# A change to a kernel

A Trainium2 kernel in Tile. Each change is traced through the code before it is run; then its result is given, and at the end why.

## The inputs

From the reference program:

~~~python
D_MODEL = 1024
BATCH = 1
SEQ = 1024
DEPTH = 1
DEC_BATCH = 8
DEC_SEQ = 4
PAST_LEN = 2048
PAGE_SIZE = 128
N_HEADS = 8
QK_NOPE = 64
QK_ROPE = 32
QK_HEAD = QK_NOPE + QK_ROPE
V_HEAD = 64
Q_LORA = 384
KV_LORA = 256
ROPE_THETA = 10000.0
Q_BLOCK = 128
D_CONV = D_MODEL // 2
CONV_WIDTH = 31
D_FF = -(-8 * D_MODEL // (3 * 256)) * 256
D_IN = 2 * D_CONV + Q_LORA + KV_LORA + QK_ROPE + 2 * D_MODEL
EPS = 1e-6
kernel_name = "conformer_conv_mla_gated_hybrid_step"
_drawn_inputs = setup_inputs
def setup_inputs(seed: int = 0) -> dict:
    key = jax.random.key(seed)
    ks = jax.random.split(key, 32)
    n_pages = PAST_LEN // PAGE_SIZE
    n_used = DEC_BATCH * n_pages
    n_phys = n_used + n_used // 4
    f32 = jnp.float32
    def w(k, shape, fan_in):
        return jax.random.normal(k, shape, f32) * (fan_in ** -0.5)
    def gain(k, shape):
        return 1.0 + 0.05 * jax.random.normal(k, shape, f32)
    page_table = jax.random.permutation(ks[5], n_phys)[:n_used].reshape(DEC_BATCH, n_pages).astype(jnp.int32)
    return {
        "x_prompt": jax.random.normal(ks[0], (BATCH, SEQ, D_MODEL), f32),
        "x_sample": jax.random.normal(ks[1], (DEC_BATCH, DEC_SEQ, D_MODEL), f32),
        "cache_kv_latent": jax.random.normal(ks[2], (DEPTH, n_phys, PAGE_SIZE, KV_LORA), f32),
        "cache_k_rope": jax.random.normal(ks[3], (DEPTH, n_phys, PAGE_SIZE, QK_ROPE), f32),
        "state_conv": 0.5 * jax.random.normal(ks[4], (DEPTH, DEC_BATCH, CONV_WIDTH - 1, D_CONV), f32),
        "page_table": page_table,
        "norm_mix_g": gain(ks[6], (DEPTH, D_MODEL)),
        "w_in": w(ks[7], (DEPTH, D_MODEL, D_IN), D_MODEL),
        "q_a_norm_g": gain(ks[8], (DEPTH, Q_LORA)),
        "w_uq": w(ks[9], (DEPTH, Q_LORA, N_HEADS * QK_HEAD), Q_LORA),
        "kv_a_norm_g": gain(ks[10], (DEPTH, KV_LORA)),
        "w_uk": w(ks[11], (DEPTH, KV_LORA, N_HEADS, QK_NOPE), KV_LORA),
        "w_uv": w(ks[12], (DEPTH, KV_LORA, N_HEADS, V_HEAD), KV_LORA),
        "q_norm_g": gain(ks[13], (DEPTH, QK_NOPE + QK_ROPE // 2)),
        "k_norm_g": gain(ks[14], (DEPTH, QK_NOPE + QK_ROPE // 2)),
        "w_o_mla": w(ks[15], (DEPTH, N_HEADS * V_HEAD, D_MODEL), N_HEADS * V_HEAD),
        "conv_w": w(ks[16], (DEPTH, CONV_WIDTH, D_CONV), CONV_WIDTH),
        "conv_b": 0.02 * jax.random.normal(ks[17], (DEPTH, D_CONV), f32),
        "conv_ln_g": gain(ks[18], (DEPTH, D_CONV)),
        "conv_ln_b": 0.02 * jax.random.normal(ks[19], (DEPTH, D_CONV), f32),
        "w_conv_out": w(ks[20], (DEPTH, D_CONV, D_MODEL), D_CONV),
        "w_out": w(ks[21], (DEPTH, D_MODEL, D_MODEL), D_MODEL),
        "norm_ffn_g": gain(ks[22], (DEPTH, D_MODEL)),
        "w_gate": w(ks[23], (DEPTH, D_MODEL, D_FF), D_MODEL),
        "w_up": w(ks[24], (DEPTH, D_MODEL, D_FF), D_MODEL),
        "w_down": w(ks[25], (DEPTH, D_FF, D_MODEL), D_FF),
    }
def setup_inputs(seed=0):
    import zlib
    import numpy as np
    out = dict(_drawn_inputs(seed))
    spreads = {}
    factors = {'cache_kv_latent': 2.683,
     'cache_k_rope': 5.086,
     'q_a_norm_g': 8.0,
     'q_norm_g': 8.0,
     'k_norm_g': 8.0,
     'conv_b': 4.168,
     'conv_ln_g': 2.938,
     'conv_ln_b': 8.0}
    for name, (base, spread) in spreads.items():
        noise = np.random.default_rng([zlib.crc32(name.encode()), seed]).standard_normal(out[name].shape)
        drawn = base * np.exp(spread * noise) if base else spread * noise
        out[name] = __import__('jax').numpy.asarray(drawn.astype(out[name].dtype))
    for name, factor in factors.items():
        out[name] = (out[name] * factor).astype(out[name].dtype)
    return out
~~~

## The kernel

This version passes the check below. Parts that the changes do not touch are left out, as marked.

~~~python
import math
from contextlib import ExitStack
import numpy as np
import concourse.bass as bass
import concourse.tile as tile
from concourse import bass_isa, mybir
from concourse.masks import make_identity
F32 = mybir.dt.float32
F32R = mybir.dt.float32r
I32 = mybir.dt.int32
AF = mybir.ActivationFunctionType
ALU = mybir.AluOpType
# ... lines 13 to 17 left out
NP_ = 1024
# ... lines 19 to 23 left out
H = 8
DN, DR, DH, DV = 64, 32, 96, 64
QL, KL = 384, 256
# ... lines 27 to 34 left out
def f(ap):
    return ap.bitcast(F32)
def build(tc, a, o, upto="Z", dbg=None):
    nc = tc.nc
    live = []
    V, S, G, TE, SP = nc.vector, nc.scalar, nc.gpsimd, nc.tensor, nc.sync
# ... lines 41 to 60 left out
    def split(hi, lo, src, eng=None):
        S.copy(hi, src)
        (eng or V).tensor_tensor(out=lo, in0=src, in1=f(hi), op=ALU.subtract)
    def rsqrt(r, v, t):
        V.tensor_scalar(out=r.bitcast(I32), in0=v.bitcast(I32), scalar1=-0.5, scalar2=1597463007.0, op0=ALU.mult, op1=ALU.add)
        for _ in range(3):
            V.scalar_tensor_tensor(out=t, in0=r, scalar=-0.5, in1=r, op0=ALU.mult, op1=ALU.mult)
            V.tensor_tensor(t, t, v, ALU.mult)
            V.scalar_tensor_tensor(out=r, in0=t, scalar=1.5, in1=r, op0=ALU.add, op1=ALU.mult)
            yield
# ... lines 71 to 79 left out
    csT = cp.tile([P, 2, NS], F32, name="csT")
# ... lines 81 to 136 left out
        G.tensor_tensor(out=st[:n, 2:3], in0=st[:n, 1:2], in1=nhalf[:n, 0:1], op=ALU.pow)
# ... lines 138 to 158 left out
        G.tensor_tensor(out=st2[:n, 4:6], in0=st2[:n, 2:4], in1=nhalf[:n, 0:2], op=ALU.pow)
# ... lines 160 to 164 left out
        G.tensor_tensor(out=pr[:n, 1, :], in0=pr[:n, 0, :], in1=cc[:n, i, :], op=ALU.mult)
        G.tensor_tensor(out=pr[:n, 2, 0:16], in0=pr[:n, 0, 16:32], in1=ss[:n, i, 0:16], op=ALU.mult)
        G.tensor_tensor(out=pr[:n, 2, 16:32], in0=pr[:n, 0, 0:16], in1=ss[:n, i, 16:32], op=ALU.mult)
        G.tensor_tensor(out=pe_all[:n, i, :], in0=pr[:n, 1, :], in1=pr[:n, 2, :], op=ALU.add)
# ... lines 169 to 176 left out
    def back(i):
# ... lines 178 to 186 left out
        if i == 8:
            S.copy(csT, p2[:, 0:2, :n])
    pw = psa.tile([P, 4, P], F32, tag="u", name="pw", bufs=2)
    for _ in range(20):
# ... lines 191 to 334 left out
    def adv(k):
        for _ in range(k):
# ... lines 337 to 352 left out
    def ln_b(q):
        cs = slice(q * CH, (q + 1) * CH)
        V.tensor_tensor(y[:, :, cs], y[:, :, cs], lnp[q][:, :CH].unsqueeze(1).to_broadcast([P, 4, CH]), ALU.subtract)
# ... lines 356 to 367 left out
        G.tensor_tensor(out=st[:, 1], in0=st[:, 0], in1=nhalf[:SUB, 0:4], op=ALU.pow)
        lnp[q] = pb.tile([SUB, 4, P], F32, tag="lnrb", name="lnrb", bufs=1)
        V.tensor_copy(lnp[q], st[:, 1].unsqueeze(2).to_broadcast([SUB, 4, P]))
    def ln_c(q):
        cs = slice(q * CH, (q + 1) * CH)
        pr = psb.tile([P, 512], F32, tag="s", name="ps", bufs=8)
        for j in range(4):
            TE.transpose(pr[:, j * SUB:(j + 1) * SUB], lnp[q][:, j], ident[:SUB, :SUB])
        V.tensor_tensor(y[:, :, cs], y[:, :, cs], pr[:, :CH].unsqueeze(1).to_broadcast([P, 4, CH]), ALU.mult)
        for c2 in range(2):
            sz = pb.tile([P, 2, CH], F32, tag="up", name="sz", bufs=2)
            for c in (2 * c2, 2 * c2 + 1):
                g_, b_ = gsm[:, 4 + c:5 + c], gsm[:, 8 + c:9 + c]
                S.activation(sz[:, c % 2], y[:, c, cs], AF.Sigmoid, scale=g_, bias=b_)
                V.tensor_scalar(out=y[:, c, cs], in0=y[:, c, cs], scalar1=g_, scalar2=b_, op0=ALU.mult, op1=ALU.add)
            ys = y[:, 2 * c2:2 * c2 + 2, cs]
            V.tensor_tensor(ys, ys, sz, ALU.mult)
            split(cvh[:, 2 * c2:2 * c2 + 2, cs], cvl[:, 2 * c2:2 * c2 + 2, cs], ys)
    gates = iter(range(1, 16))
    def g(k=0, then=None):
        gate(next(gates), then)
        adv(k)
    glu(0)
    glu(1)
    adv(27)
    g(9)
    glu(2)
    adv(18)
    g(9)
    g(9)
    glu(3)
    adv(18)
    for _ in range(6):
        g(9)
    adv(1000)
    for q in range(NCH):
        ln_a(q)
    g()
    g()
    def mean(q):
        ln_mm(q)
        ln_b(q)
    def var(q):
        ln_var(q)
        if q:
            ln_c(q - 1)
    g(then=mean)
    g(then=var)
    g(then=lambda q: q == 0 and ln_c(2))
    w_c = [wload(wp, a["w_conv_out"][0, :, 0:2 * P], 4, 2 * P)]
    g()
    psb.release()
    pb.release()
    hp.release()
    usp.release()
    if stop("B"):
        return
    fpre = pool("fpre", side="right")
    qab = fpre.tile([P, 512], F32, tag="f0", name="qab").rearrange("p (k h q) -> p k h q", k=2, h=H)
    qpe = fpre.tile([P, 264], F32, tag="f1", name="qpe")[:, 0:256].rearrange("p (h q) -> p h q", h=H)
    sN = fpre.tile([P, 264], F32, tag="f2", name="sN")[:NS, 0:256].rearrange("p (b h t) -> p b h t", b=NB, h=H)
    idx = fpre.tile([P, NB], I32, name="idx")
    idx2 = fpre.tile([P, 2, NB], I32, name="idx2")
    qkv = pool("qkv", side="right")
# ... lines 432 to 438 stand in the diff
        wl = dp.tile([P, kb, n], F32R, name=name + "l")
        for k in range(kb):
            m = n if n <= 512 else n // 2
            for c0 in range(0, n, m):
                wr = dq.tile([P, 512], F32, tag="wnr", name="wnr", bufs=2)
                SP.dma_start(wr[:, :m], src[k * P:(k + 1) * P, c0:c0 + m])
                split(wh[:, k, c0:c0 + m], wl[:, k, c0:c0 + m], wr[:, :m], G)
        return wh, wl
    def ck(i):
        t = vhl[:, 4 + i // 2].rearrange("p h a d -> p (h a d)")[:, i % 2 * 512:(i % 2 + 1) * 512]
        return t.rearrange("p (a k q) -> p a k q", a=2, k=2)
    def d_splitk(i):
        split(ck(i)[:, 0], ck(i)[:, 1], cT[:, 3:5, i * P:(i + 1) * P])
    cqs = {}
    def d_splitq(i):
        n, t0 = tok(i), i * P
        ch = dq.tile([P, 3, P], F32R, tag="ch", name="ch", bufs=3)
        cl = dq.tile([P, 3, P], F32R, tag="cl", name="cl", bufs=3)
        split(ch[:, :, :n], cl[:, :, :n], cT[:, 0:3, t0:t0 + n])
        cqs[i] = (ch, cl)
    psc = pool("psc", space=PSUM)
    sgs = []
    corder = [(2 * m2 + e, q) for m2 in range(4) for q in range(NCH) for e in range(2)]
    def c_in():
        m, q = corder[len(sgs)]
        sgs.append(kn[:, len(sgs) % 8].rearrange("p h d -> p (h d)")[:, :CH])
        SP.dma_start(sgs[-1], sg_d[m, :, q * CH:(q + 1) * CH])
    for _ in range(4):
        c_in()
    for m2 in range(4):
        if m2 < 3:
            w_c.append(wload(wp, a["w_conv_out"][0, :, (m2 + 1) * 2 * P:(m2 + 2) * 2 * P], 4, 2 * P, G))
        if m2 == 1:
            wuq = wnat(dq, a["w_uq"][0], 3, H * DH, "wuq")
        if m2 == 2:
            wuk = wnat(dq, a["w_uk"][0].rearrange("c h d -> c (h d)"), 2, H * DN, "wuk")
            gq = dq.tile([P, DH], F32, name="gq")
            gk = dq.tile([P, DH], F32, name="gk")
            for gt, nm in ((gq, "q_norm_g"), (gk, "k_norm_g")):
                SP.dma_start(gt[:, 0:80], a[nm][0].partition_broadcast(P))
                SP.dma_start(gt[:, 80:96], a[nm][0, 64:80].partition_broadcast(P))
            V.scalar_tensor_tensor(out=gq, in0=gq, scalar=-SCALE, in1=gk, op0=ALU.mult, op1=ALU.mult)
            d_splitq(8)
            d_splitq(0)
        if m2 == 3:
            for i in range(4):
                d_splitk(i)
            d_splitq(1)
            for i in range(4, 8):
                d_splitk(i)
        for n_ in range(6 * m2, 6 * m2 + 6):
            m, q = corder[n_]
            pq = tmm1(psc, w_c[m2], 4, m % 2 * P, cvh, cvl, q)
            sg = sgs[n_]
            V.tensor_tensor(sg, pq[:, :CH], sg, ALU.mult)
            if len(sgs) < 8 * NCH:
                c_in()
            SP.dma_start(m1_d[m, :, q * CH:(q + 1) * CH], sg)
    psc.release()
    cvp.release()
    wp.release()
    if stop("C"):
        return
    pd_ = pool("pd", side="right")
    psd = pool("psd", space=PSUM)
    wuv = wnat(pd_, a["w_uv"][0].rearrange("c h d -> c (h d)"), 2, H * DV, "wuv")
    pe2 = pd_.tile([P, NT], F32, name="pe2")
    pes = pd_.tile([P, NT, DR], F32, name="pes")
    S.activation(pes, pe_all, AF.Square)
    V.tensor_reduce(pe2, pes, AX.X, ALU.add)
    qs = pd_.tile([NS, H, DH], F32, name="qs")
    wukr = pd_.tile([P, 2, 512], F32, name="wukr")
    SP.dma_start(wukr, a["w_uk"][0].rearrange("(k p) h d -> p k (h d)", p=P))
    pts = pd_.tile([P, NB], I32, name="pts")
    for pg in range(NPG):
        SP.dma_start(pts[8 * pg:8 * pg + 8, :], a["page_table"][:, pg].partition_broadcast(8))
    sub = pd_.tile([P, NB], I32, name="sub")
    G.iota(sub, pattern=[[0, NB]], base=0, channel_multiplier=1)
    V.tensor_single_scalar(sub, sub, 7, op=ALU.bitwise_and)
    V.scalar_tensor_tensor(out=idx, in0=pts, scalar=8.0, in1=sub, op0=ALU.mult, op1=ALU.add)
    V.tensor_scalar(out=idx2[:, 0], in0=idx, scalar1=2.0, scalar2=None, op0=ALU.mult)
    V.tensor_scalar(out=idx2[:, 1], in0=idx, scalar1=2.0, scalar2=1.0, op0=ALU.mult, op1=ALU.add)
    pks, sts = {}, {}
    def d_qk(i):
        n = tok(i)
        ch, cl = cqs[i]
        if i == 8 or i % 2 == 0:
            sts[i // 2] = pd_.tile([P, 3, 2, 2, H], F32, tag="std", name="std", bufs=3)
        st, z = sts[i // 2], i % 2
        if i < 8:
            pk = pks[i] = psd.tile([P, 512], F32, tag="s", name="pk", bufs=4)
            mm3(pk[:n], range(2), lambda k: (ck(i)[:, 0, k], ck(i)[:, 1, k]),
                lambda k: (wuk[0][:, k, :], wuk[1][:, k, :]))
            sk = pd_.tile([P, H, DH], F32, tag="sqd", name="skd", bufs=3)
            S.activation(sk[:, :, 0:DN], pk.rearrange("p (h d) -> p h d", h=H), AF.Square)
            S.copy(kn[:, i, :, 0:DN], pk.rearrange("p (h d) -> p h d", h=H))
            V.tensor_reduce(st[:, 0, 1, z], sk[:, :, 0:DN], AX.X, ALU.add)
            V.tensor_scalar(out=st[:, 0, 1, z], in0=st[:, 0, 1, z], scalar1=pe2[:, i:i + 1], scalar2=None, op0=ALU.add)
            if i > 5:
                G.tensor_copy(kn[:, i, :, DN:], pe_all[:, i, :].unsqueeze(1).to_broadcast([P, H, DR]))
        pq = psd.tile([P, 2, 512], F32, tag="d", name="pq", bufs=2)
        for bk in range(2):
            mm3(pq[:n, bk, :384], range(3), lambda k: (ch[:, k, :n], cl[:, k, :n]),
                lambda k: (wuq[0][:, k, bk * 384:(bk + 1) * 384], wuq[1][:, k, bk * 384:(bk + 1) * 384]))
        qt = qn[:, i] if i < 8 else qs
        sq = pd_.tile([P, H, DH], F32, tag="sqd", name="sqd", bufs=3)
        S.activation(sq[:n].rearrange("p (b h) d -> p b (h d)", b=2), pq[:n, :, :384], AF.Square)
        S.copy(qt[:n].rearrange("p (b h) d -> p b (h d)", b=2), pq[:n, :, :384])
        V.tensor_reduce(st[:n, 0, 0, z], sq[:n], AX.X, ALU.add)
        r1 = pd_.tile([P, 2, H, DR], F32, tag="r1", name="r1", bufs=2)
        G.tensor_tensor(out=r1[:n, 0], in0=qt[:n, :, DN:], in1=cc[:n, i, :].unsqueeze(1).to_broadcast([n, H, DR]), op=ALU.mult)
        G.tensor_tensor(out=r1[:n, 1, :, 0:16], in0=qt[:n, :, DN + 16:], in1=ss[:n, i, 0:16].unsqueeze(1).to_broadcast([n, H, 16]), op=ALU.mult)
        G.tensor_tensor(out=r1[:n, 1, :, 16:32], in0=qt[:n, :, DN:DN + 16], in1=ss[:n, i, 16:32].unsqueeze(1).to_broadcast([n, H, 16]), op=ALU.mult)
        G.tensor_tensor(out=qt[:n, :, DN:], in0=r1[:n, 0], in1=r1[:n, 1], op=ALU.add)
    def d_stats(j):
# ... lines 554 to 561 stand in the diff
        r = [sts[i // 2][:n, 2, w, i % 2] for w in range(2)]
        qt = qn[:, i] if i < 8 else qs
        V.tensor_tensor(qt[:n], qt[:n], r[0].unsqueeze(2).to_broadcast([n, H, DH]), ALU.mult)
        if i == 8:
            V.tensor_tensor(qs, qs, gq[:n].unsqueeze(1).to_broadcast([n, H, DH]), ALU.mult)
            return
        G.tensor_tensor(out=kn[:, i, :, 0:DN], in0=kn[:, i, :, 0:DN],
                        in1=r[1].unsqueeze(2).to_broadcast([P, H, DN]), op=ALU.mult)
        G.tensor_tensor(out=kn[:, i, :, DN:], in0=pe_all[:, i, :].unsqueeze(1).to_broadcast([P, H, DR]),
                        in1=r[1].unsqueeze(2).to_broadcast([P, H, DR]), op=ALU.mult)
    def d_v(i):
        pvv = psd.tile([P, 512], F32, tag="s", name="pvv", bufs=4)
        mm3(pvv, range(2), lambda k: (ck(i)[:, 0, k], ck(i)[:, 1, k]), lambda k: (wuv[0][:, k, :], wuv[1][:, k, :]))
        split(vhl[:, i, :, 0, :], vhl[:, i, :, 1, :], pvv.rearrange("p (h d) -> p h d", h=H))
    def s_prep():
        qsn = pd_.tile([NS, H, DN], F32, name="qsn")
        G.tensor_copy(qsn, qs[:, :, 0:DN])
        qrp = pd_.tile([NS, H, 4, DR], F32, name="qrp")
        V.tensor_copy(qrp, qs[:, :, DN:].unsqueeze(2).to_broadcast([NS, H, 4, DR]))
        wukT = pd_.tile([P, 4, KL], F32, name="wukT")
        yield
        for p in range(4):
            pt = psd.tile([P, 512], F32, tag="s", name="ptw", bufs=4)
            for k in range(2):
                TE.transpose(pt[:, k * P:(k + 1) * P], wukr[:, k, p * P:(p + 1) * P], ident)
            S.copy(wukT[:, p], pt[:, 0:KL])
        qsT = pd_.tile([P, 4, 2, NS], F32, name="qsT")
        G.memset(qsT, 0.0)
        yield
        pt = psd.tile([P, 512], F32, tag="s", name="ptq", bufs=4)
        for p in range(4):
            TE.transpose(pt[:, p * NS:(p + 1) * NS], qsn[:, 2 * p:2 * p + 2, :].rearrange("p h d -> p (h d)"), ident[:NS, :NS])
        for e in range(2):
            ps4 = pt[e * DN:(e + 1) * DN, 0:P].rearrange("p (c q) -> p c q", c=4)
            S.copy(qsT[e * DN:(e + 1) * DN, :, e, :], ps4)
        pq = psd.tile([P, 512], F32, tag="s", name="pqp", bufs=4)
        for h in range(H):
            TE.transpose(pq[:, h * NS:(h + 1) * NS], qrp[:, h].rearrange("p j r -> p (j r)"), ident[:NS, :NS])
        V.tensor_copy(qpe, pq[:, 0:256].rearrange("p (h q) -> p h q", h=H))
        yield
        pq = psd.tile([P, 512], F32, tag="s", name="pqa", bufs=4)
        for k in range(2):
            for p in range(4):
                TE.matmul(pq[:, k * 256 + p * 64:k * 256 + (p + 1) * 64], wukT[:, p, k * P:(k + 1) * P],
                          qsT[:, p].rearrange("p e q -> p (e q)"), start=True, stop=True)
        V.tensor_copy(qab.rearrange("p k h q -> p (k h q)"), pq)
        yield
        peTn = pd_.tile([DR, NS], F32, name="peTn")
        pt = psd.tile([P, 512], F32, tag="s", name="ptn", bufs=4)
        TE.transpose(pt[:DR, :NS], pe_all[:NS, 8, :], ident[:NS, :NS])
        S.copy(peTn, pt[:DR, :NS])
        mN = pd_.tile([NS, NS], F32, name="mN")
        G.memset(mN, 0.0)
        G.affine_select(out=mN, in_=mN, compare_op=ALU.is_ge, fill=-BIG, base=0, pattern=[[1, NS]], channel_multiplier=-1)
        G.affine_select(out=mN.rearrange("p (b t) -> p b t", b=NB), in_=mN.rearrange("p (b t) -> p b t", b=NB),
                        compare_op=ALU.is_ge, fill=-BIG, base=0, pattern=[[-4, NB], [0, TN]], channel_multiplier=1)
        yield
        pkn = psd.tile([P, 2, 512], F32, tag="d", name="pkn", bufs=2)
        for k in range(2):
            TE.matmul(pkn[:NS, 0, :], csT[:, k, :], wukr[:, k, :], start=(k == 0), stop=(k == 1))
        for k in range(2):
            TE.matmul(pkn[:NS, 1, :256], csT[:, k, :], qab[:, k].rearrange("p h q -> p (h q)"), start=(k == 0), stop=False)
        TE.matmul(pkn[:NS, 1, :256], peTn, qpe[:DR].rearrange("p h q -> p (h q)"), start=False, stop=True)
        sqn = pd_.tile([NS, H, DN], F32, name="sqn")
        S.activation(sqn, pkn[:NS, 0, :].rearrange("p (h d) -> p h d", h=H), AF.Square)
        sn = pd_.tile([NS, 4, H], F32, name="sn")
        V.tensor_reduce(sn[:, 0], sqn, AX.X, ALU.add)
        pen2 = pd_.tile([NS, DR], F32, name="pen2")
        pen1 = pd_.tile([NS, 1], F32, name="pen1")
        S.activation(pen2, pe_all[:NS, 8, :], AF.Square, accum_out=pen1)
        V.tensor_scalar(out=sn[:, 1], in0=sn[:, 0], scalar1=pen1, scalar2=1.0 / DH, op0=ALU.add, op1=ALU.mult)
        V.tensor_scalar(out=sn[:, 1], in0=sn[:, 1], scalar1=EPS, scalar2=None, op0=ALU.add)
        G.tensor_tensor(out=sn[:, 2], in0=sn[:, 1], in1=nhalf[:NS, 0:H], op=ALU.pow)
        sN1 = pd_.tile([NS, H, NS], F32, name="sN1")
        V.tensor_tensor(sN1, pkn[:NS, 1, :256].rearrange("p (h q) -> p h q", h=H), sn[:, 2].unsqueeze(2).to_broadcast([NS, H, NS]), ALU.mult)
        V.tensor_tensor(sN1, mN.unsqueeze(1).to_broadcast([NS, H, NS]), sN1, ALU.subtract)
        V.tensor_copy(sN.rearrange("p b h t -> p h b t"), sN1.rearrange("p h (b t) -> p h b t", b=NB))
    sp = s_prep()
    S.activation(pd_.tile([P, 1], F32, name="exp0"), nhalf[:, 0:1], AF.Exp)
    d_qk(8)
    d_stats(4)
    for i in range(8):
        if i > 0 and i + 1 < 8:
            d_splitq(i + 1)
        d_qk(i)
        if i == 0:
            d_post(8)
            next(sp)
        elif i % 2:
            d_stats(i // 2)
        else:
            d_post(i - 2)
            d_post(i - 1)
        if i > 1:
            d_v(i - 2)
            next(sp, None)
        if i == 3:
            pgq = psd.tile([P, 512], F32, tag="s", name="pgq", bufs=4)
            TE.transpose(pgq[:DH, 0:P], gq, ident)
            S.copy(gqT, pgq[:DH, 0:1])
    next(sp, None)
    d_v(6)
    d_v(7)
    psd.release()
    pd_.release()
    dq.release()
    ctp.release()
    if stop("D"):
        return
    atp = pool("atp")
    att = atp.tile([P, 4, NP_], F32, name="att")
    pfx = pool("pfx")
    craw0 = pfx.tile([P, 8, KL], F32, name="craw0")
    peN0 = pfx.tile([P, NPG, DR], F32, name="peN0")
    panh = pfx.tile([P, 2, 2, 288], F32R, name="panh")
    panl = pfx.tile([P, 2, 2, 288], F32R, name="panl")
    pv3 = [t.rearrange("p k g c -> p (k g) c") for t in (panh, panl)]
    qahi = pfx.tile([P, 512], F32R, name="qahi")
    qphi = pfx.tile([P, 256], F32R, name="qphi")
    bds = [[pfx.tile([P, 4, NS], F32R, name=n) for n in ("bdh0", "bdl0")]]
# ... lines 682 to 688 stand in the diff
    rop_v = a["cache_k_rope"][0].rearrange("n (s t) c -> (n s) (t c)", t=16)
    pe_ = pool("pe", side="right")
    pse = pool("pse", space=PSUM)
    mask = pe_.tile([P, NP_], F32, name="mask")
    with tc.high_priority(offset=400):
        G.memset(mask[:, NP_ - P:], 0.0)
        mk = G.affine_select(out=mask[:, NP_ - P:], in_=mask[:, NP_ - P:], compare_op=ALU.is_ge, fill=BIG, base=0, pattern=[[-1, P]], channel_multiplier=1)
    sq_ = {b: {} for b in range(NB)}
    def f_rope(b, t):
        sq_[b]["peN"] = t
        G.indirect_dma_start(out=t.rearrange("p g r -> p (g r)"), out_offset=None, in_=rop_v,
                             in_offset=bass.IndirectOffsetOnAxis(ap=idx[:, b:b + 1], axis=0))
    def f_lat(b, e, t):
        G.indirect_dma_start(out=t.rearrange("p g c -> p (g c)"), out_offset=None, in_=lat_v,
                             in_offset=bass.IndirectOffsetOnAxis(ap=idx2[:, e, b:b + 1], axis=0))
        sq_[b].setdefault("cr", []).append(t)
    def f_panel(b):
        c0 = 272 * (b % 2)
        for src, pan in ((f(qahi), pv3[0]), (qab.rearrange("p k h q -> p (k h q)"), pv3[1])):
            qsrc = src.rearrange("p (kh b t) -> p kh b t", b=NB, t=TN)[:, :, b, :].rearrange("p (g h) t -> p g h t", h=4)
            S.copy(pan[:, :, c0:c0 + 16].rearrange("p g (h t) -> p g h t", h=4), qsrc)
    def f_bd(b, w):
        qb = (f(qphi), qpe.rearrange("p h q -> p (h q)"))[w].rearrange("p (h b t) -> p b h t", b=NB, t=TN)[:, b]
        for j in range(4):
            js = slice(32 * j, 32 * j + 32)
            S.copy(bds[b % 2][w][js, j].rearrange("p (h t) -> p h t", h=H), qb[js])
    def f_first(n_):
        if n_ == PA:
            wukr = pe_.tile([P, NP_], F32, tag="sm", name="wukr", bufs=2)
# ... lines 718 to 724 stand in the diff
        if n_ == BA:
            f_parts()
            f_panel(0)
            f_bd(0, 0)
            f_bd(0, 1)
    qks = {}
    def e_prep(h, w, g_):
        src, nm = ((qn, "q"), (kn, "k"))[w]
        th = pe_.tile([DH, 512], F32R, tag=nm + "h", name=nm + "h", bufs=2 + w)
        tl = pe_.tile([DH, 512], F32R, tag=nm + "l", name=nm + "l", bufs=2 + w)
        pt = pse.tile([P, 4, P], F32, tag="t", name="pt", bufs=3)
        for j in range(4):
            TE.transpose(pt[:DH, j, :], src[:, g_ * 4 + j, h, :], ident)
        pp = pt[:DH].rearrange("p j q -> p (j q)")
        if w:
            split(th, tl, pp)
        else:
            S.activation(th, pp, AF.Copy, scale=gqT)
            V.scalar_tensor_tensor(out=tl, in0=pp, scalar=gqT, in1=f(th), op0=ALU.mult, op1=ALU.subtract)
        qks[h, w, g_] = (th, tl)
    prs, pts_, at = {}, {}, {}
    def e_score(h, i):
        qh, ql = qks[h, 0, i // 4]
        n = P * (i + 1)
        ps_ = pse.tile([P, NP_], F32, tag="S", name="ps_", bufs=2)
        qc = slice(i % 4 * P, (i % 4 + 1) * P)
        for g_ in range(i // 4 + 1):
            kh, kl = qks[h, 1, g_]
            m = min(512, n - g_ * 512)
            d = ps_[:, g_ * 512:g_ * 512 + m]
            TE.matmul(d, qh[:, qc], kh[:, :m], start=True, stop=False)
            TE.matmul(d, qh[:, qc], kl[:, :m], start=False, stop=False)
            at["PE"] = TE.matmul(d, ql[:, qc], kh[:, :m], start=False, stop=True).ins
        st = pe_.tile([P, 3], F32, tag="ste", name="ste", bufs=6)
        sm = pe_.tile([P, NP_], F32, tag="sm", name="sm", bufs=2)
        x = V.tensor_tensor_reduce(out=sm[:, :n], in0=ps_[:, :n], in1=mask[:, NP_ - n:], scale=1.0, scalar=BIG,
                                   op0=ALU.add, op1=ALU.min, accum_out=st[:, 0:1])
        at.setdefault("DVE", x.ins)
        pr = pe_.tile([P, NP_], F32, tag="pr", name="pr", bufs=5)
        at["ACT"] = S.activation(pr[:, :n], sm[:, :n], AF.Exp, scale=-1.0, bias=st[:, 0:1], accum_out=st[:, 1:2]).ins
        V.reciprocal(st[:, 2:3], st[:, 1:2])
        at["POOL"] = G.tensor_tensor(out=pr[:, :n], in0=pr[:, :n], in1=st[:, 2:3].to_broadcast([P, n]), op=ALU.mult).ins
        prs[h, i] = pr
    def e_trans(h, i):
        c, e = i // 2, i % 2
        if e == 0:
            nk = 6 + 2 * (c % 2)
            PTh = pe_.tile([P, nk, 256], F32R, tag=f"PTh{nk}", name="PTh", bufs=1)
            PTl = pe_.tile([P, nk, 256], F32R, tag=f"PTl{nk}", name="PTl", bufs=1)
            if c == 0:
                G.memset(f(PTh[:, 1, 0:P]), 0.0)
                G.memset(f(PTl[:, 1, 0:P]), 0.0)
            pts_[h, c] = (PTh, PTl)
        PTh, PTl = pts_[h, c]
        pr = prs[h, i]
        for j0 in range(0, i + 1, 4):
            gn = min(4, i + 1 - j0)
            pt = pse.tile([P, 4, P], F32, tag="t", name="pt", bufs=3)
            for j in range(gn):
                TE.transpose(pt[:, j, :], pr[:, (j0 + j) * P:(j0 + j + 1) * P], ident)
            split(PTh[:, j0:j0 + gn, e * P:(e + 1) * P], PTl[:, j0:j0 + gn, e * P:(e + 1) * P], pt[:, :gn, :])
    def e_pv(h, c):
        PTh, PTl = pts_[h, c]
        po = pse.tile([P, 512], F32, tag="o", name="po", bufs=1)
        nj = 2 * c + 2
        order = [0, nj - 1] + list(range(1, nj - 1))
        for x, j in enumerate(order):
            qs_ = slice(P if j == nj - 1 and c else 0, 256)
            hi = (po[:, qs_], vhl[:, j, h].rearrange("p a d -> p (a d)"), PTh[:, j, qs_])
            lo = (po[:DV, qs_], vhl[:, j, h, 0, :], PTl[:, j, qs_])
            for z, (d, l, r) in enumerate((lo, hi) if x else (hi, lo)):
                TE.matmul(d, l, r, start=(x == 0 and z == 0), stop=(x == nj - 1 and z == 1))
        to = pe_.tile([DV, 256], F32, tag="to", name="to", bufs=2)
        S.copy(to, po[DV:P, 0:256])
        b = (h % 2) * DV
        V.tensor_tensor(att[b:b + DV, h // 2, c * 256:(c + 1) * 256], po[:DV, 0:256], to, ALU.add)
    flat = [(h, i) for h in range(H) for i in range(8)]
    AH = 4
    with tc.high_priority(offset=400):
        e_prep(0, 0, 0)
        e_prep(0, 1, 0)
        S.activation(mask[:, 0:NP_ - P].rearrange("p (j q) -> p j q", j=7), ident.unsqueeze(1).to_broadcast([P, 7, P]), AF.Copy, scale=0.0)
# ... lines 807 to 812 stand in the diff
                    eng.tensor_tensor(out=t[:, i], in0=t[:, i], in1=rr3[:, w, i % 2].unsqueeze(2).to_broadcast([P, H, DH]), op=ALU.mult)
    with tc.issue_after(at["PE"]):
        e_prep(0, 0, 1)
        e_prep(0, 1, 1)
    pw = pse.tile([P, 512], F32, tag="o", name="po", bufs=1)
    with tc.issue_after(at["PE"]):
        for _ in range(4):
            TE.matmul(pw, vhl[:, 0, 0].rearrange("p a d -> p (a d)"), vhl[:, 0, 0:4].rearrange("p h a d -> p (h a d)"), start=True, stop=True)
    ahead = {1: (0, 0), 2: (1, 0), 3: (1, 1), 4: (0, 1)}
    LA, BA, PA = 8, 24, 40
    for n_, (h, i) in enumerate(flat):
        with tc.issue_after(at["ACT"]), tc.issue_after(at["POOL"]):
            f_first(n_)
        if i in ahead and h + 1 < H:
            e_prep(h + 1, *ahead[i])
        if n_ + AH < len(flat):
            e_score(*flat[n_ + AH])
        e_trans(h, i)
        if n_ > 1 and i % 2 == 1:
            ph, pi = flat[n_ - 2]
            e_pv(ph, pi // 2)
    e_pv(H - 1, 3)
    pse.release()
    pe_.release()
    qkv.release()
    if stop("E"):
        return
    xp = pool("xp", side="right")
    xT = xp.tile([P, 8, T], F32, name="xT")
    wfx = pool("wfx", side="right")
    def whl():
        return [wfx.tile([P, 512], F32R, tag=t, name=t, bufs=3) for t in ("wh", "wl")]
    pfT = pool("pfT", side="right")
    pfM = pool("pfM", side="right")
    pfS = pool("pfS", side="right")
    pfB = pool("pfB", side="right")
    psf = pool("psf", space=PSUM)
    peN1 = pfM.tile([P, NPG, DR], F32, name="peN1")
    craw1 = pfT.tile([P, 8, KL], F32, name="craw1")
    craw2 = pfM.tile([P, 8, KL], F32, name="craw2")
    craws = (craw0, craw1, craw2)
    f_lat(0, 1, craw1)
    bds.append([pfS.tile([P, 4, NS], F32R, name=n) for n in ("bdh1", "bdl1")])
    for t in bds[1]:
        G.memset(f(t), 0.0)
    def f_nat(b, pg):
        s = sq_[b]
        e, j = divmod(pg, 8)
        z = (2 * b + e) % 3
        if j == 0:
            pn = pfT if z == 1 else pfB
            nh = pn.tile([P, 8, KL + 2], F32R, tag=f"cNh{z}", name=f"cNh{z}", bufs=1)
            nl = pn.tile([P, 8, KL], F32R, tag=f"cNl{z}", name=f"cNl{z}", bufs=1)
            G.memset(f(nh[:, :, KL:KL + 2]), 1.0)
            s["nt", e] = (nh, nl)
        nh, nl = s["nt", e]
        craw = s["cr"][e]
        S.copy(nh[:, j, 0:KL], craw[:, j])
        G.tensor_tensor(out=nl[:, j], in0=craw[:, j], in1=f(nh[:, j, 0:KL]), op=ALU.subtract)
        s.setdefault("nat", []).append((nh[:, j], nl[:, j], P))
    def f_pe(b):
# ... lines 874 to 926 left out
    def f_norm(b, p0, p1):
# ... lines 928 to 935 left out
        for _ in rsqrt(rr, ssf, rt):
# ... lines 937 to 945 left out
                               in1=rr.unsqueeze(2).to_broadcast([P, n * H, TN]), op0=ALU.mult, op1=ALU.mult)
        last = p1 == NPG
        V.tensor_reduce(s["mx"][:, 2 if p0 else 0, :], sa[:, p0:p1 + last].rearrange("p g q -> p q g"), AX.X, ALU.max)
        if p0:
            V.tensor_tensor(s["mx"][:, 0, :], s["mx"][:, 0, :], s["mx"][:, 2, :], ALU.max)
        yield
    def f_max1(b):
        s = sq_[b]
        pt = psf.tile([P, 512], F32, tag="o", name="ptm", bufs=2)
        TE.transpose(pt[:NS, 0:P], s["mx"][:, 0, :], ident)
        m1 = pfB.tile([NS, 1], F32, tag="m1", name="m1", bufs=2)
        V.tensor_reduce(m1, pt[:NS, 0:P], AX.X, ALU.max)
        s["mb"] = pfB.tile([NS, P], F32, tag="mb", name="mb", bufs=1)
        S.copy(s["mb"], m1.to_broadcast([NS, P]))
    def f_max2(b):
        s = sq_[b]
        s["pm"] = psf.tile([P, 512], F32, tag="o", name="pm", bufs=2)
        s["pmt"] = TE.transpose(s["pm"][:, 0:NS], s["mb"], ident[:NS, :NS]).ins
    def f_soft(b, parts=((0, NPG + 1),)):
        s = sq_[b]
        sa, pm = s["sa"], s["pm"]
        phl = pfB.tile([P, NPG + 1, 2, NS], F32R, tag="phl", name="phl", bufs=2)
        for p0, p1 in parts:
            sp = sa[:, p0:p1]
            V.tensor_tensor(sp, sp, pm[:, 0:NS].unsqueeze(1).to_broadcast([P, p1 - p0, NS]), ALU.subtract)
            S.activation(sp, sp, AF.Exp)
            S.copy(phl[:, p0:p1, 0, :], sp)
            V.tensor_tensor(phl[:, p0:p1, 1, :], sp, f(phl[:, p0:p1, 0, :]), ALU.subtract)
        s["phl"] = phl
    def f_pv(b, p0, p1):
        s = sq_[b]
        phl = s["phl"]
        if p0 == 0:
            s["po"] = psf.tile([P, 512], F32, tag="o", name="po", bufs=2)
        po = s["po"]
        pages = s["nat"] + [(cnh, cnl, NS)]
        for pg in range(p0, p1):
            nh, nl, kk = pages[pg]
            hi = (po[:64, 0:KL + 2], phl[:kk, pg].rearrange("p a q -> p (a q)"), nh)
            lo = (po[:32, 0:KL], phl[:kk, pg, 0, :], nl)
            for z, (d, l, r) in enumerate((hi, lo) if pg == 0 else (lo, hi)):
                TE.matmul(d, l, r, start=(pg == 0 and z == 0), stop=(pg == NPG and z == 1))
        if p1 <= NPG:
            return
        to = pfT.tile([P, NPG, DR], F32, tag="pes", name="tof", bufs=1).rearrange("p g r -> p (g r)")[:NS, 0:KL + 2]
        S.copy(to, po[32:64, 0:KL + 2])
        V.tensor_tensor(to, po[:32, 0:KL + 2], to, ALU.add)
        ri = pfB.tile([NS, 1], F32, tag="ri", name="ri", bufs=2)
        V.reciprocal(ri, to[:, KL:KL + 1])
        bs = (b % 4) * 32
        S.activation(olat[bs:bs + 32, b // 4, :], to[:, 0:KL], AF.Copy, scale=ri)
    oT = pfB.tile([P, 2, H, NS], F32, name="oT")
    olat = pfB.tile([P, 2, KL], F32, name="olat")
    cnh = pfB.tile([NS, KL + 2], F32R, name="cnh")
    cnl = pfB.tile([NS, KL], F32R, name="cnl")
    split(cnh[:, 0:KL], cnl, csn)
    G.memset(f(cnh[:, KL:KL + 2]), 1.0)
    xts = {}
    def x_load(i, z):
        xt = craws[z].rearrange("p (e t) c -> p e (t c)", e=2)
        if i < 8:
            SP.dma_start(xt, a["x_prompt"][0, i * P:(i + 2) * P, :].rearrange("(e p) d -> p e d", p=P))
# ... lines 1008 to 1014 stand in the diff
        for j in range(8):
            TE.transpose(pt[:, j // 4, (j % 4) * P:(j % 4) * P + n], xts[i][:n, j * P:(j + 1) * P], ident[:n, :n])
        (V.tensor_copy if i in XV else S.copy)(xT[:, :, i * P:i * P + n], pt.rearrange("p g (j q) -> p (g j) q", j=4)[:, :, :n])
    f_pe(0)
    f_tr(0, 0)
    f_tr(0, 1)
    f_pe2(0)
    flat = [(b, pg) for b in range(NB) for pg in range(NPG)]
    NA, PA_ = 4, 8
    norm = iter(())
    FL0, FL1 = 5, 13
    for n_, (b, pg) in enumerate(flat):
        last = b + 1 == NB
        if n_ + 2 < len(flat):
            f_tr(*flat[n_ + 2])
        f_mm(b, pg)
        with tc.issue_after(sq_[b]["at"]):
            if not last or pg < 12:
                if n_ >= NA:
                    f_nat(*flat[n_ - NA])
            else:
                for k in ((8, 9), (10, 11), (12, 13), (14, 15))[pg - 12]:
                    f_nat(b, k)
            if pg == 8 and not last:
                f_panel(b + 1)
            if pg in (9, 10) and not last:
                f_bd(b + 1, pg - 9)
        if pg == FL0 and not last:
            f_rope(b + 1, (peN0, peN1)[(b + 1) % 2])
            f_lat(b + 1, 0, craws[(2 * b + 2) % 3])
        if pg == FL1 and not last:
            f_lat(b + 1, 1, craws[(2 * b + 3) % 3])
        if b > 0:
            if pg < 4:
                next(norm)
            if pg == 4:
                f_max1(b - 1)
            if pg == 5:
                f_max2(b - 1)
                f_soft(b - 1)
            if pg >= PA_ and not (last and pg > 11):
                f_pv(b - 1, 2 * (pg - PA_), 2 * (pg - PA_) + (2 if pg < 15 else 3))
        if not last:
            if pg == 11:
                f_pe(b + 1)
            if pg == 12:
                f_pe2(b + 1)
            if pg == NPG - 1:
                norm = f_norm(b, 0, NPG)
        else:
            if pg == 5:
                wuvr = pfT.tile([P, 2, 512], F32, tag="pthl", name="wuvr", bufs=1)
                SP.dma_start(wuvr, a["w_uv"][0].rearrange("(k p) h d -> p k (h d)", p=P))
                x_load(0, 1)
                wor = [t.rearrange("p (k j) r -> p k (j r)", k=4) for t in (peN0, peN1)]
                for e in range(2):
                    SP.dma_start(wor[e], a["w_o_mla"][0, :, e * P:(e + 1) * P].rearrange("(k p) c -> p k c", p=P))
            if pg == 9:
                x_tr(0)
                x_tr(1)
                x_load(4, 1)
            if pg == 12:
                x_load(2, 2)
                for _ in f_norm(b, 0, 12):
                    pass
    for _ in f_norm(NB - 1, 12, NPG):
        pass
# ... lines 1082 to 1097 left out
    with tc.issue_after(sq_[NB - 1]["pmt"]):
# ... lines 1099 to 1103 left out
    for _ in range(8):
# ... lines 1105 to 1163 left out
    def sums(u, part):
        w = src[u]
        if part == 0:
            w[7], w[6] = rawtile(), rawtile()
            V.tensor_tensor(out=w[7], in0=w[1], in1=w[5], op=ALU.subtract)
            G.tensor_tensor(out=w[5], in0=w[5], in1=w[4], op=ALU.add)
            V.tensor_tensor(out=w[6], in0=w[5], in1=w[1], op=ALU.subtract)
        else:
            w[3] = rawtile()
            G.tensor_tensor(out=w[3], in0=w[2], in1=w[6], op=ALU.subtract)
# ... lines 1174 to 1182 left out
    def pieces(t):
        if isinstance(t, list):
            ps = [(x[:, 0:2 * P], slice(2 * P * n_, 2 * P * (n_ + 1))) for n_, x in enumerate(t)]
        elif len(t.shape) == 3:
# ... lines 1187 to 1190 left out
    def issue(n_):
        while len(ops_) <= min(n_, len(oseq) - 1):
            u, x = oseq[len(ops_)]
            if (u, x) in place:
                hi, lo = place[u, x]()
            else:
                hi, lo = whl()
            eng = (V, G)[len(ops_) % 2]
            (hp_, hb), (lp_, lb) = pieces(hi), pieces(lo)
            for (h_, c), (l_, _) in zip(hp_, lp_):
                S.copy(h_, src[u][x][:, c])
                eng.tensor_tensor(out=l_, in0=src[u][x][:, c], in1=f(h_), op=ALU.subtract)
# ... lines 1203 to 1243 left out
    for q in range(NCH):
        cs = slice(q * CH, min((q + 1) * CH, NP_))
        for c in range(4):
            split(ath[:, c, cs], atl[:, c, cs], att[:, c, cs])
# ... lines 1248 to 1270 left out
    B = {}
# ... lines 1272 to 1300 left out
        G.tensor_tensor(out=st[:, 1], in0=st[:, 0], in1=nhalf[:SUB, 0:3], op=ALU.pow)
# ... lines 1302 to 1304 left out
    def norm_c(c):
# ... lines 1306 to 1313 left out
        def fin(n_, m, x, eng):
            hi, lo = [B[n_][:, z, m, qs_] for z in range(2)]
            S.copy(hi, x)
            eng.tensor_tensor(out=lo, in0=x, in1=f(hi), op=ALU.subtract)
        ts = {}
        def first(m, t):
# ... lines 1320 to 1323 left out
            G.tensor_tensor(out=t1, in0=b12, in1=l11, op=ALU.subtract)
            G.tensor_tensor(out=t1, in0=t1, in1=h11, op=ALU.subtract)
# ... lines 1326 to 1328 left out
        def second(m):
            b12, b22, t1 = ts[m][0:3]
            V.tensor_tensor(out=b12, in0=b22, in1=b12, op=ALU.subtract)
            V.tensor_tensor(out=t1, in0=b22, in1=t1, op=ALU.subtract)
# ... lines 1333 to 1359 left out
    def norm_d(c, m):
        qs_ = slice(c % 2 * CQ, (c % 2 + 1) * CQ)
        h2_, l2_, h21, l21 = [f(B[n_][:, z, m, qs_]) for n_ in (6, 2) for z in range(2)]
        hi, lo = [B[4][:, z, m, qs_] for z in range(2)]
# ... lines 1364 to 1368 left out
        G.tensor_tensor(out=t, in0=t, in1=l21, op=ALU.subtract)
        G.tensor_tensor(out=t, in0=t, in1=h21, op=ALU.subtract)
        S.copy(hi, t)
        V.tensor_tensor(out=lo, in0=t, in1=f(hi), op=ALU.subtract)
    def go(w, n):
        for _ in range(n):
# ... lines 1375 to 1433 left out
    def d_sums(g_, p):
        a11, a12, a21, a22 = [dw[g_, p, i, j] for i in range(2) for j in range(2)]
        for eng, o_, x, y_, op, n_ in ((G, a11, a11, a21, ALU.subtract, 2), (G, a21, a21, a22, ALU.add, 0),
                                       (V, a22, a22, a11, ALU.subtract, 1), (G, a12, a12, a22, ALU.subtract, 3)):
# ... lines 1438 to 1441 left out
    def product(u, n_, q, ahead):
        hi, lo = operand(u, n_, ahead)
        pt = bank()[:, :CQ]
        qs_ = slice(q * CQ, (q + 1) * CQ)
        mm3(pt, range(4), lambda k: (hi[k], lo[k]), lambda k: (B[n_][:, 0, k, qs_], B[n_][:, 1, k, qs_]))
        t = tmps.setdefault((u, q), {})
        def into(i, n, x, op=ALU.add):
# ... lines 1449 to 1462 left out
            for eng, o_, x, y_, op_, n2 in ((V, b22, b22, b12, ALU.subtract, 7), (V, b12, b12, b11, ALU.subtract, 5),
                                            (G, b11, b22, b11, ALU.add, 6), (G, b21, b11, b21, ALU.subtract, 4)):
# ... lines 1465 to 1480 left out
        elif n_ == 4:
            into(1, 0, t[3], ALU.subtract)
# ... lines 1483 to 1485 left out
    ct = [ctile(F32) for _ in range(8)]
    def eight(q, i, x):
# ... lines 1488 to 1490 left out
        for z, (j, b_) in enumerate(zip(w, x)):
            hi, lo = operand(u0, ((1, 2), (5, 4))[i][j], 0)
            mm3(pt, range(4), lambda k: (hi[k], lo[k]), lambda k: (B[b_][:, 0, k, qs_], B[b_][:, 1, k, qs_]),
# ... lines 1494 to 1560 left out
    DB = {}
# ... lines 1562 to 1564 left out
    def d_bl(n, get=lambda: ctile(F32)):
        while len(dbt) < min(n, len(dbs)):
            xi, k = dbs[len(dbt)]
            ts = [get() for _ in range(2)]
# ... lines 1569 to 1571 left out
    def d_b(n):
        while len(DB) < min(n, len(dbs)):
            x, ts = dbs[len(DB)], dbt[len(DB)]
            hi, lo = slots[len(DB) % 22]
            for q in range(2):
                qs_ = slice(q * CQ, (q + 1) * CQ)
                S.copy(hi[:, qs_], ts[q])
                V.tensor_tensor(out=lo[:, qs_], in0=ts[q], in1=f(hi[:, qs_]), op=ALU.subtract)
            DB[x] = (hi, lo)
# ... lines 1581 to 1594 left out
    def d_w(n):
        while len(dwo) < min(n, len(dws)):
            n_ = len(dwo)
            w = dwr[n_]
            m = w.shape[1]
            hi, lo = [t[:, 0:m] for t in (whl() if n_ % 9 < 3 else slots[22 + n_ % 9 - 3])]
            S.copy(hi, w)
            V.tensor_tensor(out=lo, in0=w, in1=f(hi), op=ALU.subtract)
            dwo.append((hi, lo))
# ... lines 1604 to 1609 left out
    bk = [bank() for _ in range(8)]
# ... lines 1611 to 1620 left out
    def d_mm(pt, xi, p, m, q, k):
        hi, lo = dwo[(2 * xi + p) * 6 + k // 2]
# ... lines 1623 to 1625 left out
        mm3(pt[:, :CQ], (0,), lambda _: (hi[:, c], lo[:, c]), lambda _: (bh[:, qs_], bl[:, qs_]), k == 0, k == NF2 - 1)
    TO = {1: ((0, 0), (0, 1), (1, 0), (1, 1)), 2: ((0, 0),), 6: ((0, 1), (1, 0), (1, 1)), 7: ((1, 0), (1, 1)),
          4: ((1, 0),), 5: ((0, 1), (1, 1)), 3: ((0, 1),)}
    def d_add(pt, x, p, m, q):
        for i, n in TO[x]:
            mo, cs = 4 * i + 2 * p + m, slice((2 * n + q) * CQ, (2 * n + q + 1) * CQ)
            V.tensor_tensor(xT[:, mo, cs], xT[:, mo, cs], pt[:, :CQ], ALU.subtract if x == 4 else ALU.add)
# ... lines 1633 to 1694 left out
def kernel(**inputs):
# ... lines 1696 to 1702 left out
    for n, v in host.items():
        arrays[f"in_{n}"] = v
        a[n] = nc.dram_tensor(f"in_{n}", v.shape, mybir.dt.from_np(v.dtype), kind="ExternalInput").ap()
    for n, shape in _OUTS:
        o[n] = nc.dram_tensor(f"out_{n}", shape, F32, kind="ExternalOutput").ap()
# ... lines 1708 to 1710 left out
    return tuple(r.results[0][f"out_{n}"] for n, _ in _OUTS)
~~~

## The check

Each version is built for the chip and then run in the instruction-level simulator with its race detector on. The run must end, and the outputs must be finite and agree with the reference within bounds. A version can fail by a data race, a semaphore race, a deadlock, NaN or inf, wrong values, a read of memory that it has not written, or a refusal by the build. The simulator fills memory that was never written with NaN and refuses most reads of bytes that still belong to an earlier tile. Tile gives a tile its slot at its first write; tiles of one tag take their slots in the order in which the code first writes them, while other ready work may be reordered; a deadlock over slots is found when the kernel is built. The race detector takes semaphore waits and drains, with what follows from them, as order. Queue order serves between TensorE's matmuls and transposes, except in the row-tile case below; on another engine it does not order a compute instruction's write after an earlier compute instruction's read, whatever the distance. It also counts as data races, when nothing orders them, two engines on one PSUM bank and 32-partition quadrant, reads included; two matmuls from different row tiles of one tiling mode into one bank and quadrant; and two Pool instructions in which different Q7 cores both read or both write the same 16 partitions, the cores being counted from each operand's start partition. A wait on an engine's compute instruction covers its earlier compute instructions. Most reads of SBUF or PSUM bytes last written under another tensor's name are refused, padding included.

## Change 1, to the kernel above

~~~diff
--- before.py
+++ after.py
@@ -432,7 +432,7 @@
     qn = qkv.tile([P, 8, H, DH], F32, name="qn")
     kn = qkv.tile([P, 8, H, DH], F32, name="kn")
     vhl = qkv.tile([P, 8, H, 2, DV], F32R, name="vhl")
-    rr3 = csT[:, 0].rearrange("p (w z h) -> p w z h", w=2, z=2)
+    rr3, rv3 = [csT[:, z].rearrange("p (w z h) -> p w z h", w=2, z=2) for z in range(2)]
     dq = pool("dq", side="right")
     def wnat(dp, src, kb, n, name):
         wh = dp.tile([P, kb, n], F32R, name=name + "h")
@@ -554,8 +554,10 @@
         n = P if j < 4 else NS
         st = sts[j]
         t, v, r = (st[:n, x] if j < 4 else st[:n, x, 0, 0] for x in range(3))
+        if j == 3:
+            v = rv3
         V.tensor_scalar(out=v, in0=t, scalar1=1.0 / DH, scalar2=EPS, op0=ALU.mult, op1=ALU.add)
-        for _ in rsqrt(rr3 if j == 3 else r, v, t):
+        for _ in rsqrt(r, v, t) if j != 3 else ():
             pass
     def d_post(i):
         n = tok(i)
@@ -682,7 +684,8 @@
     def f_parts():
         for hi, v in ((qahi, qab.rearrange("p k h q -> p (k h q)")), (qphi, qpe.rearrange("p h q -> p (h q)"))):
             S.copy(hi, v)
-            G.tensor_tensor(out=v, in0=v, in1=f(hi), op=ALU.subtract)
+            for c in range(0, v.shape[1], 256):
+                G.tensor_tensor(out=v[:, c:c + 256], in0=v[:, c:c + 256], in1=f(hi[:, c:c + 256]), op=ALU.subtract)
         for t in bds[0]:
             G.memset(f(t), 0.0)
     lat_v = a["cache_kv_latent"][0].rearrange("n (s t) c -> (n s) (t c)", t=8)
@@ -718,7 +721,8 @@
             SP.dma_start(wukr.rearrange("p (k c) -> p k c", k=2), a["w_uk"][0].rearrange("(k p) h d -> p k (h d)", p=P))
             wv = wukr.rearrange("p (k g c) -> p (k g) c", k=2, g=2)
             S.copy(pv3[0][:, :, 16:272], wv)
-            G.tensor_tensor(out=pv3[1][:, :, 16:272], in0=wv, in1=f(pv3[0][:, :, 16:272]), op=ALU.subtract)
+            for k in range(4):
+                G.tensor_tensor(out=pv3[1][:, k, 16:272], in0=wv[:, k], in1=f(pv3[0][:, k, 16:272]), op=ALU.subtract)
         if n_ == LA:
             f_rope(0, peN0)
             f_lat(0, 0, craw0)
@@ -807,6 +811,9 @@
         for n_ in range(AH):
             e_score(*flat[n_])
         at0 = at["DVE"]
+        with tc.issue_after(at0):
+            for _ in rsqrt(rr3, rv3, att[:, 3, 0:2 * 2 * H].rearrange("p (w z h) -> p w z h", w=2, z=2)):
+                pass
         for i in (6, 7):
             for eng, t, w in ((V, qn, 0), (G, kn, 1)):
                 with tc.issue_after(at0), tc.issue_after(mk.ins):
@@ -1008,7 +1015,7 @@
         else:
             SP.dma_start(xt[:NS, 0], a["x_sample"].rearrange("b t d -> (b t) d"))
         xts[i], xts[i + 1] = xt[:, 0], xt[:, 1]
-    XV = (5, 7)
+    XV = (6, 7)
     def x_tr(i):
         n = tok(i)
         pt = psf.tile([P, 2, 512], F32, tag="d", name="ptx", bufs=2)
~~~

### Trace

1. Hunks in order.
   - `rr3, rv3`: adds a second view, over `csT[:, 1]`, beside the one over `csT[:, 0]`. No new tile.
   - `d_stats`: for j == 3 the mean plus EPS goes to `rv3`, and the rsqrt is skipped.
   - `f_parts`: the Pool subtract on `qab`/`qpe` is cut into 256-column pieces.
   - `f_first` at PA: the Pool subtract into `panl` is cut into four over k.
   - Phase E head: the skipped rsqrt runs under `issue_after(at0)`, with `att[:, 3, 0:32]` as scratch.
   - `XV`: (5, 7) becomes (6, 7), which swaps the engines that evacuate x blocks 5 and 6.

2. View shapes. `csT` is `[P, 2, NS]` with NS = 8·4 = 32. `"p (w z h)"` with w=2, z=2 gives h = 8, so both views are [128,2,2,8]. In `d_stats(3)`, `t = st[:n, 0]` comes from `[P, 3, 2, 2, H]` with n = 128, which is [128,2,2,8] too. The shapes match.

3. Is `csT[:, 1]` still needed when `d_stats(3)` overwrites it? The printed reads are in `s_prep`: `TE.matmul(pkn[:NS, 0, :], csT[:, k, :], ...)` and the 256-column one, both for k = 0 and 1. They stand after the fifth `yield`. Counting `next(sp)`:
   - i=0 reaches yield 1 and i=1 makes no call.
   - i=2 reaches yield 2 (qsT memset), i=3 yield 3 (qpe), i=4 yield 4 (qab), i=5 yield 5 (mN).
   - i=6 runs the pkn part to the end.

   `d_stats(i // 2)` with value 3 runs at i=7, after that trip. The VectorE write therefore follows the TensorE read in traced order, and Tile turns this write-after-read into a wait. A later printed use of `csT` exists only through the two views; phase F takes `csn`, another name. Omitted lines could read `csT` again, but none is visible.

4. Is the input of `d_stats(3)` complete? `sts[3]` is made at i=6. `d_qk(6)` writes `st[:, 0, 1, 0]` and `st[:n, 0, 0, 0]`, and `d_qk(7)` writes the z = 1 pair. All 32 columns are present. The slice `st[:, 2]` of this tile is unread and unwritten: `d_post` is called for 8, then at i=2 for 0 and 1, at i=4 for 2 and 3, at i=6 for 4 and 5. Nobody calls it for 6 or 7, so the missing r is never used there.

5. Other j. For j = 0, 1, 2 and 4, `rsqrt(r, v, t) if j != 3` is the old call with the same r. For j = 3 the loop goes over `()`. `d_post(8)` reads `sts[4]` slot 2, which `d_stats(4)` fills. No change there.

6. Who consumes `rr3`? `eng.tensor_tensor(out=t[:, i], in0=t[:, i], in1=rr3[:, w, i % 2]...)` for i = 6 and 7. In the new text the rsqrt loop is traced before it, so each multiply has a read-after-write on `rr3`, including the Pool one across engines. First rsqrt instruction: `out=r.bitcast(I32), in0=v.bitcast(I32)` reads `rv3`, written in `d_stats(3)` under the name csT, and writes `rr3`. Next, `out=t, in0=r, in1=r` writes the scratch before `V.tensor_tensor(t, t, v, ...)` reads it. No unwritten byte is read. The arithmetic is the old one: three rounds on the same value.

7. Does the generator body run inside the `with`? `for _ in rsqrt(...): pass` exhausts it inside the block, so all ten VectorE instructions get a NoSync edge to `at0`. Operands are all SBUF from partition 0, so the two-input quadrant rule, which the Trainium skill's page on VectorE perf modes gives as a hang condition, is not touched.

8. Can the edge form a cycle? `at.setdefault("DVE", x.ins)` keeps the `tensor_tensor_reduce` of (0,0). It needs `ps_` (blocks 0 to 3 of qn and kn, group 0), the mask and an `sm` slot. None depends on `rr3`. The Pool multiplies of kn[6], kn[7] wait on VectorE rsqrt, which follows at0, which needs `mk` on Pool. Those multiplies are themselves under `issue_after(mk.ins)`, so mk stands in front of them. The normalisation multiplies on Pool for (0,0) to (0,3) need VectorE reciprocals, not rr3. No loop closes.

9. The scratch in `att`. It becomes att's first write, earlier than `e_pv(0, 0)`. `atp` is opened after `ctp.release()`, and everything under the earlier pools was traced before, so the slot waits only for older work. `atp` holds that one printed tile, with no rotation to wait on. Are the scratch bytes rewritten before the real read? `att[b:b + DV, h // 2, c * 256:...]` with h=6 (b=0) and h=7 (b=64), c=0 covers partitions 0–127, columns 0–255 of plane 3. That contains the 32 scratch columns, and `ath` reads follow. Those writes are VectorE after old VectorE reads of the scratch. Queue order alone would not order them, but the overlap is tracked in one tile and Tile emits the wait.

10. Is kn[6], kn[7] used before scaling? `e_score(0, 0..3)` uses g_ = 0 only. `e_prep(0, 0, 1)` and `e_prep(0, 1, 1)` are traced after the multiplies, so they read the scaled blocks.

11. `f_parts` pieces. `v.shape[1]` is 512 for qab: c = 0 and 256. For qpe it is 256: c = 0 alone. The union is the old range. `S.copy(hi, v)` reads v first; each in-place piece waits for it and for hi. The pieces are disjoint and start at partition 0, so each Q7 core keeps its own 16 partitions. `f(hi[:, c:c + 256])` is a same-size bitcast in SBUF. `f_panel(0)` and `f_bd(0, ...)` come later and depend on every piece they overlap.

12. Panel pieces. `wv` is [P, 4, 256] from 1024 columns; `wv[:, k]` is [P, 256], and `pv3[1][:, k, 16:272]` is 256 wide too. k = 0 through 3 covers all four (k g) rows. The `sm` slot of wukr is released after all accessors, all four Pool reads among them. Output columns 16–271 do not meet panel columns 0–15 or 272–287.

13. `XV`. `(V.tensor_copy if i in XV else S.copy)(xT[...], pt...)`: block 5 goes to ScalarE and block 6 to VectorE. Both may read PSUM and write fp32 SBUF. The tile `ptx` owns its two banks, with one reader after the transposes; the next user of the "d" slot waits for that reader. The calls for 5 and 6 are in left-out lines, but the copy reads and writes the same elements from either engine.

14. Weighing. No fault follows from a printed line. The riskiest access is the overwrite of `csT[:, 1]` in `d_stats(3)`, closed by the yield count that puts `csT[:, k, :]` at i=6. The next is the scratch in `att`, closed by the h = 6 and 7 writes of plane 3. What remains is an unseen later use of csT or an unseen scheduling constraint. The forecast is that the version passes.

Verdict before the run: it passes the check (chance of passing: 90 in 100).

### Result

The version passed the check.

## Why change 1 passed

A near version read memory that it had not written, or went out of bounds:

~~~text
RuntimeError: Attempt to read data for sbuf tensor std_4091 (id: 311) accessed memory that's potentially conflicting with
  - cvh_1195 (line 275, 
~~~

From that version to this one:

~~~diff
--- before.py
+++ after.py
@@ -558,5 +558,5 @@
             v = rv3
         V.tensor_scalar(out=v, in0=t, scalar1=1.0 / DH, scalar2=EPS, op0=ALU.mult, op1=ALU.add)
-        for _ in rsqrt(r, v, t) if j < 3 else ():
+        for _ in rsqrt(r, v, t) if j != 3 else ():
             pass
     def d_post(i):
~~~

The place where this change could most easily break is the set of j for which `d_stats` skips the rsqrt. Only j == 3 has a later home for it: `rsqrt(rr3, rv3, ...)` at the head of phase E. `for _ in rsqrt(r, v, t) if j != 3 else ():` keeps the call for j = 0, 1, 2 and 4.

The case j = 4 is the sample block. `d_stats(4)` must write slot 2 of `sts[4]`, because `d_post(8)` takes `sts[i // 2][:n, 2, w, i % 2]` and multiplies `qt[:n]` by `r[0]`. With `if j < 3` that slot has no writer. `d_post(8)` then reads bytes of a `std` tile last written under an earlier name. The message says so: `std_4091` against `cvh_1195`. The part of it shown names no reading instruction, so `d_post(8)` is the likely reader; the differing line leaves no other consumer of an unfilled slot 2, as `d_post` is never called for 6 or 7 in the printed loop.

The deciding rule is the check's own: most reads of bytes last written under another tensor's name are refused, this one among them.

The overwrite of `csT[:, 1]` by `v = rv3` also holds: the sixth `next(sp)`, at i = 6, finishes the `csT[:, k, :]` matmuls before `d_stats(3)` at i = 7.

The trace in hindsight. Step 5 decided it: "`d_post(8)` reads `sts[4]` slot 2, which `d_stats(4)` fills". That is exactly what the near version removes. Step 4 closes the other half, slot 2 of `sts[3]` having no reader. Recounted: `d_post` covers 8, then 0 to 5; `s_prep` has five yields and ends at i = 6; rsqrt issues 1 + 3·3 = 10 instructions; the scratch has 32 columns.

Step 14 ranked the `csT` overwrite and the `att` scratch above the j = 4 case, although step 5 had closed that case. Steps 3 and 13 rested partly on left-out lines: a later use of `csT`, and the calls `x_tr(5)` and `x_tr(6)`. The pass settles both doubts for the simulator; chip not run.

To carry over. When a change defers a computation for one value of an index, list every value the function is called with, here 4 for the sample block as well as 0 to 3, and match each skipped write with its reader or its new home.
